# A change to a kernel

A Trainium2 kernel in raw Bass. Each change is traced through the code before it is run; then its result is given, and at the end why.

## The inputs

From the reference program:

~~~python
D_MODEL = 1024
BATCH = 1
SEQ = 512
DEPTH = 2
M_HEADS = 4
M_HEAD_DIM = 256
M_WIDTH = M_HEADS * M_HEAD_DIM
M_CHUNK = 128
CONV_WIDTH = 5
ATT_SLOTS = 8
ATT_HEAD_DIM = 64
ATT_PATTERNS = ((128, 1), (512, 4), (2048, 16))
N_PATTERNS = 3
ATT_HEADS = ATT_SLOTS * N_PATTERNS
ATT_WIDTH = ATT_HEADS * ATT_HEAD_DIM
ATT_OUT = ATT_SLOTS * ATT_HEAD_DIM
D_FF = -(-8 * D_MODEL // (3 * 256)) * 256
DN_ALPHA = (2 * DEPTH) ** 0.25
DN_BETA = (8 * DEPTH) ** -0.25
LN_EPS = 1e-5
NEG = -1e30
IN_SECTIONS = (2 * M_WIDTH, M_WIDTH, M_WIDTH, 4 * M_HEADS, 3 * ATT_WIDTH, 2 * D_MODEL)
N_IN = sum(IN_SECTIONS)
HEAD_DIM = 64
EPS = 1e-6
LRU_WIDTH = D_MODEL // 2
LRU_BLOCKS = 8
LRU_BLOCK = LRU_WIDTH // LRU_BLOCKS
LRU_CONV = 4
LRU_C = 8.0
SB_HEADS = 8
SB_WIDTH = SB_HEADS * HEAD_DIM
Q_BLOCK = 128
N_EVEN_SPLITS = 5
SWA_HEADS = D_MODEL // HEAD_DIM
SWA_KV_HEADS = 4
SWA_GROUP = SWA_HEADS // SWA_KV_HEADS
WINDOW = 128
D_FF_2 = 2816
FFN_CONV = 3
N_EVEN = (DEPTH + 1) // 2
def setup_inputs(seed=0):
    out = dict(first_inputs(seed))
    for name, value in second_inputs(seed + 1).items():
        if name != "x":
            out[name + "_2"] = value
    return out
def setup_inputs(seed=0):
    import zlib
    import numpy as np
    out = dict(_drawn_inputs(seed))
    spreads = {}
    factors = {'conv_w': 5.983,
     'conv_b': 64.0,
     'gn_w': 8.0,
     'b_ada': 5.513,
     'norm_mix_g_2': 8.0,
     'norm_ffn_g_2': 7.621,
     'ev_conv_b_2': 4.595,
     'ev_ba_2': 8.0,
     'ev_bx_2': 8.0,
     'ev_qn_g_2': 8.0,
     'ev_kn_g_2': 21.799,
     'od_qn_g_2': 24.319,
     'od_kn_g_2': 28.196,
     'od_sinks_2': 64.0,
     'ffn_conv_b_2': 8.0}
    for name, (base, spread) in spreads.items():
        noise = np.random.default_rng([zlib.crc32(name.encode()), seed]).standard_normal(out[name].shape)
        drawn = base * np.exp(spread * noise) if base else spread * noise
        out[name] = __import__('jax').numpy.asarray(drawn.astype(out[name].dtype))
    for name, factor in factors.items():
        out[name] = (out[name] * factor).astype(out[name].dtype)
    return out
~~~

## The kernel

This version passes the check below. Parts that the changes do not touch are left out, as marked.

~~~python
from contextlib import ExitStack
import numpy as np
import concourse.bass as bass
from concourse import mybir
from concourse.alu_op_type import AluOpType as ALU
F32 = mybir.dt.float32
F32R = mybir.dt.float32r
ACT = mybir.ActivationFunctionType
AX = mybir.AxisListType
S = 512
D = 1024
NT = D // 128
# ... lines 13 to 18 left out
SLOPES = [float(np.float32(2.0) ** np.float32(-8.0 * h / 24)) for h in range(1, 25)]
OFF = [0, 512, 896, 1152, 1280]
# ... lines 21 to 23 left out
BASE = 16512
ARENA = BASE + 112 * KB + 256
C_ID, C_ONE, C_TRI, C_ND1, C_ND2, C_GI = 0, 128, 256, 384, 512, 640
C_SEL = 672
NCONST = C_SEL + 512
def shape_constants():
# ... lines 30 to 43 left out
    nd0 = np.zeros((128, 1024), np.float32)
# ... lines 45 to 68 left out
class Null:
# ... lines 70 to 72 left out
    def rearrange(self, *_, **__):
        return self
    def bitcast(self, _):
        return self
    def unsqueeze(self, _):
        return self
    def to_broadcast(self, _):
        return self
# ... lines 81 to 85 left out
class Lane:
# ... lines 87 to 95 left out
    def wait_ge(self, sem, n):
        if n > self.past.get(sem, 0):
            self.past[sem] = n
            self.e.wait_ge(self.sems.get(sem), n)
    def prior(self):
        return self.name, self.count.get(self.name, 0)
    def af(self, o, i, f, *keys, **k):
        return self.e.activation(o, i, f, **k).then_inc(*self.done(*keys))
    def cp(self, o, i, *keys):
        if self.name == "act":
            return self.e.activation(o, i, ACT.Copy).then_inc(*self.done(*keys))
        return self.e.tensor_copy(o, i).then_inc(*self.done(*keys))
# ... lines 108 to 113 left out
    def stt(self, o, a, s, b, op0, op1, *keys):
        return self.e.scalar_tensor_tensor(out=o, in0=a, scalar=s, in1=b, op0=op0, op1=op1).then_inc(*self.done(*keys))
    def recip(self, o, i, *keys):
        return self.e.reciprocal(o, i).then_inc(*self.done(*keys))
    def red(self, o, i, op, *keys, **k):
        return self.e.tensor_reduce(o, i, AX.X, op, **k).then_inc(*self.done(*keys))
    def scan(self, o, a, b, init, op0, op1, *keys):
        return self.e.tensor_tensor_scan(o, a, b, init, op0, op1).then_inc(*self.done(*keys))
    def memset(self, o, x, *keys):
        return self.e.memset(o, x).then_inc(*self.done(*keys))
# ... lines 124 to 128 left out
    def mm(self, o, l, r, start, stop, *keys):
        m = self.e.matmul(o, l, r, start=start, stop=stop)
        return m.then_inc(*self.done(*keys)) if keys else m
    def tr(self, o, i, idn, *keys):
        m = self.e.transpose(o, i, idn)
        return m.then_inc(*self.done(*keys)) if keys else m
def program(nc, A, out, order):
# ... lines 136 to 142 left out
    def on(name, *key):
        return name, 0 if dry else known[name, key[0] if len(key) == 1 else key]
# ... lines 145 to 149 left out
    def ring(name, kb, n, width, dt=F32, base=ARENA):
        step = width * 4 / KB
        return [at(f"{name}{i}", kb + i * step, [128, width], dt, base) for i in range(n)]
# ... lines 153 to 158 left out
    CO = at("CO", 100, [128, NCONST], F32, BASE)
# ... lines 160 to 168 left out
    ST = at("ST", cb, [128, 3, 2, 4, 8], F32, BASE)
# ... lines 170 to 176 left out
    ident = CO[:, C_ID:C_ID + 128]
# ... lines 178 to 195 left out
    def bank(p, group, key, *emptied_by):
        b = group[turn.get(group, 0) % len(group)]
        turn[group] = turn.get(group, 0) + 1
        for name, k in bank_out.get(b, ()):
            p.wait_ge(*on(name, k))
        bank_out[b] = emptied_by
        bank_of[key] = b
        return PS[b]
    def ps(key):
        return PS[bank_of.get(key, 0)]
# ... lines 206 to 221 left out
    def sp_load(s, i):
        split, name, lay, k0, kn, c0, cw = chunks[i]
# ... lines 224 to 232 left out
    def act_split(a, upto):
        while fed["act"] < min(upto, len(chunks)):
            i = fed["act"]
            fed["act"] += 1
            if not chunks[i][0]:
                continue
            q, n = split_slot(i), chunks[i][4] * chunks[i][6]
            a.wait_ge(*landed(i))
            if q in free_after:
                a.wait_ge(*on("pe", "used", free_after[q]))
            free_after[q] = i
            a.cp(his[q][:, 0:n], raws[i % NRAW][:, 0:n], ("hi", i))
    def pool_split(g, upto):
        while fed["pool"] < min(upto, len(chunks)):
            i = fed["pool"]
            fed["pool"] += 1
            if not chunks[i][0]:
                continue
            q, n = split_slot(i), chunks[i][4] * chunks[i][6]
            g.wait_ge(*on("act", "hi", i))
            g.tt(los[q][:, 0:n], raws[i % NRAW][:, 0:n], his[q][:, 0:n].bitcast(F32), ALU.subtract, ("lo", i))
    def soon(*key):
        return lin_end[key] + 1 + AHEAD
    def pe_lin(p, jobs, KT, XH, XL, xw=None, group=LIN):
# ... lines 257 to 280 left out
    def pe_rows(p, key, name, lay, c0, blocks, group, emptied_by, XH, XL, xw, between=None):
        banks = [bank(p, group, key + (i,), emptied_by[i]) for i in range(len(blocks))]
        for k0 in range(0, NT, 2):
            i = take((True, name, lay, k0, 2, c0, 512))
            q = split_slot(i)
            p.wait_ge(*on("act", "hi", i))
            for kt in range(2):
                k = k0 + kt
                wh, wl = (x[q][:, kt * 512:(kt + 1) * 512] for x in (his, los))
                if xw:
                    p.wait_ge(*xw(k)[0])
                    p.wait_ge(*xw(k)[1])
                for b, ((cols, m), bk) in enumerate(zip(blocks, banks)):
                    o = bk[0:m, :]
                    p.mm(o, XH[:, k, cols], wh, k == 0, False)
                    if kt == 0 and b == 0:
                        p.wait_ge(*on("pool", "lo", i))
                    p.mm(o, XH[:, k, cols], wl, False, False)
                    end = kt == 1 and b == len(blocks) - 1
                    ks = ([("used", i)] if end else []) + ([key + (b,)] if k == NT - 1 else [])
                    p.mm(o, XL[:, k, cols], wh, False, k == NT - 1, *ks)
            lin_end[key + ("c", k0 // 2)] = i
            if between:
                between(k0 // 2)
    def unit_of(u):
        return u // 12, u % 12
    def pe_fill(p):
        u, n = divmod(fed["fill"], 5)
        fed["fill"] += 1
        if u >= 48:
            return
        blk, q = unit_of(u)
        if n < 4:
            ada_chunk[u, n] = take((False, ("w_ada", "ada_w_2")[blk // 2], blk % 2, 2 * n, 2, 512 * q, 512))
            return
        p.wait_ge(*on("dve", "acc", u))
        o = bank(p, ADA, ("adr", u), ("dve", ("ad", u)))
        for m in range(4):
            p.mm(o[:, m:m + 1], ACC[:, m * 128:(m + 1) * 128], onec, True, True, *([("adr", u)] if m == 3 else []))
    def dve_fill(v):
        u, n = divmod(fed["dfill"], 5)
        fed["dfill"] += 1
        if u >= 48:
            return
        blk, q = unit_of(u)
        if n < 4:
            i = ada_chunk[u, n]
            v.wait_ge(*landed(i))
            if u and n == 0:
                v.wait_ge(*on("pe", "adr", u - 1))
            if n == 0:
                v.wait_ge(*on("act", "cs", blk // 2))
            for kt in range(2):
                w = raws[i % NRAW][:, kt * 512:(kt + 1) * 512]
                k = CS[:, 8 * (blk // 2) + 2 * n + kt:8 * (blk // 2) + 2 * n + kt + 1]
                ks = [("acd", i)] if kt else []
                if n + kt == 0:
                    v.ts(ACC[:, :], w, k, None, ALU.mult, None)
                else:
                    v.wait_ge(*v.prior())
                    v.stt(ACC[:, :], w, k, ACC[:, :], ALU.mult, ALU.add, *ks, *([("acc", u)] if n == 3 and kt else []))
            return
        v.wait_ge(*on("pe", "adr", u))
        if blk > 1:
            v.wait_ge(*on("dve", "vt", "all"))
        v.tt(AD[:, blk, 4 * q:4 * q + 4], ps(("adr", u))[:, 0:4],
             vec("b_ada" if blk < 2 else "ada_b_2", blk % 2, 4 * q, 4), ALU.add, ("ad", u))
# ... lines 348 to 354 left out
    def vec_loads(s, some, sem):
        for name, nr, n in some:
            for i in range(n):
                a, _ = plan[(name, i)]
# ... lines 359 to 393 left out
        for _ in range(20):
            pe_fill(p)
        for kt in range(NT):
# ... lines 397 to 401 left out
    def dve_start(v):
# ... lines 403 to 431 left out
        for kt in range(NT + 1):
            if kt < NT:
                if kt > 1:
                    v.wait_ge(*on("act", "uh", "n0", kt - 2))
                    v.wait_ge(*on("dve", "ul", "n0", kt - 2))
# ... lines 437 to 453 left out
        for kt in range(NT):
# ... lines 455 to 481 left out
        for i, (vn, sc) in enumerate((("ev_qn_g_2", 0.125), ("ev_kn_g_2", 1.0),
                                      ("od_qn_g_2", 0.125), ("od_kn_g_2", 1.0))):
# ... lines 484 to 499 left out
    def lo_lane(nid, kt):
        return "pool" if nid != "n0" and kt in (1, 3, 5) else "dve"
# ... lines 502 to 509 left out
        for kt in (1, 3, 5):
# ... lines 511 to 515 left out
        for kt in range(NT):
# ... lines 517 to 523 left out
    def dve_norm_ln(v, nid, rid, g, b, keep, mod, scaled_before):
# ... lines 525 to 537 left out
        for kt in range(NT):
            v.wait_ge(*on("dve", "H", rid, kt))
            v.stt(H[:, kt, :], ps(("sum", rid))[:, :], -1.0 / D, H[:, kt, :], ALU.mult, ALU.add, ("Hc", nid, kt))
# ... lines 541 to 543 left out
        if not mod:
            for kt in range(NT):
                v.stt(H[:, kt, :], H[:, kt, :], g[:, kt:kt + 1], R[:, :], ALU.mult, ALU.mult)
                v.wait_ge(*v.prior())
                v.ts(H[:, kt, :], H[:, kt, :], keep, GB[:, kt:kt + 1], ALU.mult, ALU.add, ("Hn", kt))
            return
        for kt in range(NT + 1):
            if kt < NT:
                v.stt(H[:, kt, :], H[:, kt, :], g[:, kt:kt + 1], R[:, :], ALU.mult, ALU.mult)
                v.wait_ge(*v.prior())
                if kt > 1:
                    v.wait_ge(*on("act", "uh", nid, kt - 2))
                    v.wait_ge(*on(lo_lane(nid, kt - 2), "ul", nid, kt - 2))
                v.ts(sq[kt % 2][:, :], H[:, kt, :], S1[:, kt:kt + 1], B1[:, kt:kt + 1], ALU.mult, ALU.add, ("s", nid, kt))
            if kt:
                dve_lo(v, nid, kt - 1, sq)
    def act_norm_ln(a, nid, mod):
        sq, R = norm_tiles(nid)
        for kt in range(NT):
# ... lines 563 to 568 left out
        a.af(R[:, :], ps(("var", nid))[:, :], ACT.Sqrt, ("sd", nid), scale=1.0 / D, bias=EPS_LN)
# ... lines 570 to 577 left out
        for kt in range(NT):
            a.wait_ge(*on("dve", "s", nid, kt))
            a.cp(UH[:, kt, :], sq[kt % 2][:, :], ("uh", nid, kt))
    def act_scaled(a, nid, kt, keep):
        a.wait_ge(*on("dve", "gb", nid))
        a.wait_ge(*on("dve", "s", nid, kt))
        a.af(H[:, kt, :], H[:, kt, :], ACT.Identity, ("Hs", nid, kt), scale=keep, bias=GB[:, kt:kt + 1])
# ... lines 585 to 588 left out
    def dve_norm_rms(v, nid, g, mod):
# ... lines 590 to 592 left out
        v.ts(S1, ad(blk, jsc), 1.0, None, ALU.add, None)
# ... lines 594 to 598 left out
        for kt in range(NT + 1):
            if kt < NT:
                s = sq[kt % 2][:, :]
                if kt > 1:
                    v.wait_ge(*on("act", "uh", nid, kt - 2))
                    v.wait_ge(*on(lo_lane(nid, kt - 2), "ul", nid, kt - 2))
                v.tt(s, H[:, kt, :], R[:, :], ALU.mult)
                v.wait_ge(*v.prior())
                v.ts(s, s, S1[:, kt:kt + 1], ad(blk, jsh, kt, 1), ALU.mult, ALU.add, ("s", nid, kt))
            if kt:
                dve_lo(v, nid, kt - 1, sq)
    def act_norm_rms(a, nid, squares):
# ... lines 611 to 614 left out
        a.af(R[:, :], ps(b)[:, :], ACT.Sqrt, ("sd", nid), scale=1.0 / D, bias=EPS_RMS)
        for kt in range(NT):
            a.wait_ge(*on("dve", "s", nid, kt))
            a.cp(UH[:, kt, :], sq[kt % 2][:, :], ("uh", nid, kt))
    def sum_tiles(rid):
        if ("rsq", rid) not in tiles:
            tiles["rsq", rid] = ring("rsq", 88, 2, 512), at("rsum", 92, [128, S])
        return tiles["rsq", rid]
    def pe_residual(p, rid, name, lay, KT, XH, XL, xw, sums, emptied_by=None, fill=False):
        sq, part = sum_tiles(rid)
        for m in range(NT):
            if fill:
                pe_fill(p)
# ... lines 628 to 632 left out
        o = bank(p, AUX, ("sum", rid), emptied_by)
        p.wait_ge(*on("dve", "part", rid, NT - 2))
        p.mm(o[:, :], ones, part[:, :], True, False)
        if sums == "means":
            p.wait_ge(*on("dve", "H", rid, NT - 1))
            p.mm(o[:, :], ones, H[:, NT - 1, :], False, True, ("sum", rid))
        else:
            p.wait_ge(*on("act", "sq", rid, NT - 1))
            p.mm(o[:, :], ones, sq[(NT - 2) % 2][:, :], False, True, ("sum", rid))
    def dve_residual(v, rid, gate, sums, kept, fill=False):
        sq, part = sum_tiles(rid)
        for m in range(NT):
            if fill:
                dve_fill(v)
            v.wait_ge(*kept(m))
            v.wait_ge(*on("pe", (rid, m)))
            v.stt(H[:, m, :], ps((rid, m))[:, :], gate[:, m:m + 1], H[:, m, :], ALU.mult, ALU.add, ("H", rid, m))
            if sums == "means" and 0 < m < NT - 1:
                v.wait_ge(*v.prior())
                v.tt(part[:, :], H[:, 0, :] if m == 1 else part[:, :], H[:, m, :], ALU.add, ("part", rid, m))
            elif sums == "squares" and 0 < m < NT - 1:
                v.wait_ge(*v.prior())
                v.wait_ge(*on("act", "sq", rid, m))
                v.tt(part[:, :], part[:, :], sq[(m - 1) % 2][:, :], ALU.add, ("part", rid, m))
    def act_residual(a, rid, sums, chunks_to):
# ... lines 658 to 660 left out
        for m in range(NT):
            act_split(a, chunks_to(m))
# ... lines 663 to 665 left out
                a.wait_ge(*on("dve", "H", rid, m))
                a.af(part[:, :] if m == 0 else sq[(m - 1) % 2][:, :], H[:, m, :], ACT.Square, ("sq", rid, m))
            elif sums == "turned" and m:
                act_turned(a, rid, m - 1)
        if sums == "turned":
            act_turned(a, rid, NT - 1)
    OT = at("OT", 68, [128, 4, D], F32, BASE)
    stores = {3: (0, 4), 5: (4, 6), 6: (6, 7), 7: (7, 8)}
    def pe_turned(p, rid, kt):
        o = bank(p, AUX, ("ot", kt), ("act", ("ot", kt)))
        p.wait_ge(*on("dve", "H", rid, kt))
        for b in range(4):
            p.tr(o[:, b * 128:(b + 1) * 128], H[:, kt, b * 128:(b + 1) * 128], ident, *([("ot", kt)] if b == 3 else []))
    def act_turned(a, rid, kt):
        a.wait_ge(*on("pe", "ot", kt))
        a.cp(OT[:, :, kt * 128:(kt + 1) * 128], ps(("ot", kt))[:, :].rearrange("p (b f) -> p b f", b=4), ("ot", kt))
    def sp_store(s):
        dst = out[0].rearrange("(b p) d -> p b d", p=128)
        for kt in stores:
            c = slice(128 * stores[kt][0], 128 * stores[kt][1])
            s.wait_ge(*on("act", "ot", kt))
            s.dma(dst[:, :, c], OT[:, :, c], "out", "all")
        s.wait_ge(*on("out", "all"))
    att = []
# ... lines 690 to 699 stand in the diff
        return ([(slice(0, 64), 64)] + [(slice(64 + 128 * i, 192 + 128 * i), 128) for i in range(3)]
                + [(slice(448, 512), 64)])
    def p_jobs(g):
        if g:
# ... lines 704 to 799 stand in the diff
        T = att[lay]
        def qk(P, which):
            g = P // 4
# ... lines 803 to 809 stand in the diff
                return
# ... lines 811 to 816 stand in the diff
        if lay == 0:
# ... lines 818 to 905 stand in the diff
            for kd in range(2):
                o = bank(p, (4, 5, 6), ("tt", lay, g, kd), (v_lane(kd), ("RR", lay, g, kd)))
                for b in range(4):
                    p.tr(o[0:8, b * 128:(b + 1) * 128], ST[:, g, kd, b, :], ident,
                         *([("tt", lay, g, kd)] if b == 3 else []))
    def copy_sums(e, lay, kd):
        RR = att[lay]["RR"]
        for g in range(3):
            o = ps(("tt", lay, g, kd))
            e.wait_ge(*on("pe", "tt", lay, g, kd))
            src = o[0:8, :] if g == 0 else o[0:8, :].rearrange("p (r m) -> p r m", r=4)
            dst = RR[:, g, kd, :] if g == 0 else RR[:, g, kd, :].rearrange("p (m r) -> p r m", r=4)
            e.cp(dst, src, ("RR", lay, g, kd))
    def dve_weights_a(v, lay):
        RR, MI = att[lay]["RR"], att[lay]["MI"]
        for g in range(3):
            v.wait_ge(*on("act", "RR", lay, g, 0))
        v.tt(MI[:, 0, :], RR[:, 0, 0, :], RR[:, 1, 0, :], ALU.min)
        v.wait_ge(*v.prior())
        v.tt(MI[:, 0, :], MI[:, 0, :], RR[:, 2, 0, :], ALU.min)
        v.wait_ge(*v.prior())
        for g in range(3):
            v.tt(RR[:, g, 0, :], MI[:, 0, :], RR[:, g, 0, :], ALU.subtract, ("wd", lay, g))
    def act_weights(a, lay):
        RR = att[lay]["RR"]
        for g in range(3):
            a.wait_ge(*on("dve", "wd", lay, g))
            a.af(RR[:, g, 0, :], RR[:, g, 0, :], ACT.Exp, ("we", lay, g))
    def dve_weights_b(v, lay):
        RR, MI = att[lay]["RR"], att[lay]["MI"]
# ... lines 936 to 940 left out
        v.tt(MI[:, 1, :], RR[:, 0, 1, :], RR[:, 1, 1, :], ALU.add)
        v.wait_ge(*v.prior())
        v.tt(MI[:, 1, :], MI[:, 1, :], RR[:, 2, 1, :], ALU.add)
# ... lines 944 to 948 left out
    def pe_combine(p, lay, j):
        p.wait_ge(*on("dve", "ww", lay))
        for g in range(3):
            o = bank(p, (4, 5, 6), ("cb", lay, j, g), ("dve", ("cb", lay, j, g)))
            p.mm(o[:, :], CO[0:8, C_SEL + 128 * j:C_SEL + 128 * j + 128], att[lay]["RR"][:, g, 0, :], True, True,
                 ("cb", lay, j, g))
    def dve_combine(v, lay, j):
        T = att[lay]
        N = T["NUM"]
        for g in range(3):
            v.wait_ge(*on("pe", "cb", lay, j, g))
            v.wait_ge(*on("act", "NUM", lay, 4 * g + j))
            v.tt(N[:, g, j, :], N[:, g, j, :], ps(("cb", lay, j, g))[:, :], ALU.mult, ("cb", lay, j, g))
        v.wait_ge(*v.prior())
        v.tt(N[:, 0, j, :], N[:, 0, j, :], N[:, 1, j, :], ALU.add)
        v.wait_ge(*v.prior())
        v.tt(N[:, 0, j, :], N[:, 0, j, :], N[:, 2, j, :], ALU.add, ("yb", lay, j))
    def act_combine(a, lay, j):
        T = att[lay]
        a.wait_ge(*on("dve", "yb", lay, j))
        a.cp(T["YBH"][:, j, :], T["NUM"][:, 0, j, :], ("ybh", lay, j))
    def dve_combine_lo(v, lay, j):
        T = att[lay]
        v.wait_ge(*on("act", "ybh", lay, j))
        v.tt(T["YBL"][:, j, :], T["NUM"][:, 0, j, :], T["YBH"][:, j, :].bitcast(F32), ALU.subtract, ("ybl", lay, j))
    ml = []
    for _ in range(2):
        T = dict(VM=at("VM", 46, [128, 4, D]), G4=at("G4", 62, [4, 4, S]), Z16=at("Z16", 40, [128, S]),
                 ONE=at("ONE", 42, [4, S]), RT=at("RT", 86, [4, 4, S]), NR=at("NR", 86, [4, 2, S]),
                 mq=[at(f"mq{i}", 70 + 2 * i, [128, S]) for i in range(6)], YA=at("YA", 16, [128, NT, S]),
                 PD=[at("PF", 32, [128, 1280]), at("PB", 37, [128, 1280])],
                 xr=[at(f"xr{i}", 42 + 2 * i, [128, S]) for i in range(2)],
                 PX=[at("PX0", 82, [128, 384]), at("PX1", 94, [128, 384])],
# ... lines 982 to 987 left out
    BO = [0, 128, 384, 768]
    REV = [slice(0, S), slice(S - 1, None, -1)]
# ... lines 990 to 1001 left out
    def pe_item(p, lay, x):
# ... lines 1003 to 1005 left out
        if x[0] == "mq":
            _, h, i = x
            f0 = (2 * h, 2 * h + 1, 8 + 2 * h, 9 + 2 * h)[i]
            pe_lin(p, [(key, "w_in", lay, f0 * 128, ("dve", key))], NT, UH, UL)
        else:
            pe_lin(p, [(key, "w_in", lay, 3072 + 128 * x[1], ("act", key))], NT, UH, UL)
    def pe_mlstm(p, lay):
        T = ml[lay]
        pe_lin(p, [(("gt", lay), "w_in", lay, 4096, ("act", ("Z", lay)))], NT, UH, UL)
        pe_turn_sums(p, lay)
        for half in range(2):
            pe_rows(p, ("VM", lay, half), "w_in", lay, 2048 + 512 * half,
                    [(slice(128 * b, 128 * b + 128), 128) for b in range(4)], (0, 1, 2, 3),
                    [(v_lane(b), ("VM", lay, half, b)) for b in range(4)], UH, UL, None,
                    (lambda c: pe_combine(p, lay, c)) if half else None)
            if half == 0:
                p.wait_ge(*on("dve", "ge", lay))
                o = bank(p, (4, 5, 6), ("cl", lay), ("dve", ("cl", lay)))
                for r in range(4):
                    src = (T["G4"][:, 0, :], T["G4"][:, 2, :], T["RT"][:, 0, :], T["RT"][:, 1, :])[r]
                    for b in range(4):
                        p.tr(o[:, 16 * r + 4 * b:16 * r + 4 * b + 4], src[:, b * 128:(b + 1) * 128], CO[0:4, 0:4],
# ... lines 1028 to 1030 left out
        for it in range(5):
            h = it - 1
            for sub in range(4):
                if sub == 0:
                    for d in range(2):
                        if h >= 0:
                            p.wait_ge(*on("dve", "DT", lay, h, d))
                            o = bank(p, M_AUX, ("nb", lay, h, d), ("act", ("nb", lay, h, d)))
                            p.mm(o[:, :], ones, T["DT"][:, :, :].rearrange("p a b -> p (a b)"), True, True,
                                 ("nb", lay, h, d))
                        if it < 4:
                            p.wait_ge(*on("dve", "nt", lay))
                            o = bank(p, M_AUX, ("na", lay, it, d), ("act", ("na", lay, it, d)))
                            p.mm(o[:, :], CO[0:4, it:it + 1].to_broadcast([4, 128]), T["NR"][:, d, :], True, True,
                                 ("na", lay, it, d))
                if sub == 2 and h >= 0:
                    o = bank(p, M_AUX, ("hm", lay, h), ("dve", ("hm", lay, h)))
                    for v in range(2):
                        p.wait_ge(*on("dve", "hv", lay, h, v))
                        p.mm(o[:, :], ones, T["HV"][v][:, :], v == 0, v == 1, *([("hm", lay, h)] if v else []))
                if sub == 3 and h >= 0:
                    o = bank(p, M_AUX, ("hs", lay, h), ("act", ("hd", lay, h)))
# ... lines 1053 to 1064 left out
                if it < 4 and sub > 1:
                    d = sub - 2
                    p.wait_ge(*on("dve", "PD", lay, it, 3, d))
                    for b in range(4):
                        for half in range(2):
                            p.wait_ge(*on(v_lane(b), "VM", lay, half, b))
                    for v in range(2):
                        o = bank(p, M_NB, ("n", lay, it, d, v), ("dve", ("hx", lay, it, d, v)))
                        sbs = (0, 1, 2, 3) if d == 0 else (3, 2, 1, 0)
                        for i, sb in enumerate(sbs):
                            c0, c1, f = span(d, sb)
# ... lines 1076 to 1089 left out
    def act_mlstm(a, lay):
        T = ml[lay]
# ... lines 1092 to 1099 left out
        for half in range(2):
# ... lines 1101 to 1132 left out
        for it in range(5):
            h = it - 1
            for sub in range(4):
                if m_items(it, sub):
                    act_split(a, lin_end[m_item_key(lay, m_items(it, sub))] + AHEAD)
                if sub == 0:
                    if h >= 0:
                        a.wait_ge(*on("pe", "nb", lay, h, 0))
# ... lines 1141 to 1146 left out
                    if h >= 0:
                        a.wait_ge(*on("pe", "nb", lay, h, 1))
# ... lines 1149 to 1170 left out
    def act_weight_exps(a, lay, h, t):
        T = ml[lay]
        sb, d = divmod(t, 2)
        c0, c1, f = span(d, sb)
# ... lines 1175 to 1203 left out
    def dve_mlstm(v, lay):
        T = ml[lay]
# ... lines 1206 to 1246 left out
        def diagonal(h, t):
            sb, d = divmod(t, 2)
            c0, c1, _ = span(d, sb)
# ... lines 1250 to 1259 left out
        def decayed(h, t):
            sb, d = divmod(t, 2)
            c0, c1, f = span(d, sb)
# ... lines 1263 to 1271 left out
        for it in range(5):
            h = it - 1
            for sub in range(4):
                if sub == 0 and h >= 0:
                    for d in range(2):
                        if d:
                            v.wait_ge(*on("pe", "nb", lay, h, 0))
# ... lines 1279 to 1282 left out
                if sub == 1 and h >= 0:
                    for u in range(2):
                        x = T["xr"][u]
                        v.wait_ge(*on("act", "nb", lay, h, 0))
                        v.tt(T["HV"][u][:, :], ps(("n", lay, h, 0, u))[:, :], T["NB"][0][:, :], ALU.mult, ("hx", lay, h, 0, u))
                        v.wait_ge(*on("act", "nb", lay, h, 1))
# ... lines 1289 to 1292 left out
                if sub == 2 and h >= 0:
                    v.wait_ge(*on("pe", "hm", lay, h))
# ... lines 1295 to 1319 left out
    def pool_mlstm(g, lay):
        T = ml[lay]
        pool_split(g, soon("gt", lay))
        for half in range(2):
# ... lines 1324 to 1327 left out
        for it in range(4):
            for sub in range(4):
                if m_items(it, sub):
                    pool_split(g, lin_end[m_item_key(lay, m_items(it, sub))] + AHEAD)
                if sub < 2:
                    for t in range(4 * sub, 4 * sub + 4):
                        sb, d = divmod(t, 2)
                        c0, c1, _ = span(d, sb)
# ... lines 1336 to 1338 left out
                if sub == 1:
                    for d in range(2):
                        P, X = T["PD"][d], T["PX"][d]
                        c0, c1 = ((128, OFF[1]), (BO[3], BO[2]))[d]
# ... lines 1343 to 1351 left out
    for _ in range(2):
# ... lines 1353 to 1359 left out
        T, A = gt[lay], att[lay]
        def lin(key, name, c0, ev, KT, XH, XL, xw=None):
# ... lines 1362 to 1381 left out
    def act_gating(a, lay):
        T = gt[lay]
# ... lines 1384 to 1387 left out
        def branches(m):
            if m > 2:
                a.wait_ge(*on(even_lane(m - 3), "sl", lay, m - 3))
# ... lines 1391 to 1414 left out
        T = gt[lay]
# ... lines 1416 to 1418 left out
        T = gt[lay]
# ... lines 1420 to 1465 left out
    def pe_ffn(p, f, nid):
        T = ff[f]
        n1, n2, _ = T["names"]
# ... lines 1469 to 1480 left out
        T = ff[f]
# ... lines 1482 to 1498 left out
        T = ff[f]
# ... lines 1500 to 1502 left out
        T = ff[f]
# ... lines 1504 to 1557 left out
    def pe_even(p, nid):
        def lin(key, c0, ev, xw=None):
# ... lines 1560 to 1590 left out
        def scores(h):
            i, po = h // 2, 64 * (h % 2)
            if h == 0:
                for w in range(2):
                    for x in range(4):
                        p.wait_ge(*on("dve", "hk", "e", w, x))
            for kb in range(4):
                n = 512 - 128 * kb
                o = bank(p, (0, 1, 2), ("z", h, kb), ("dve", ("z", h, kb)))
                p.mm(o[:, 0:n], EV["QK"][po:po + 64, 4 + i, kb * 128:(kb + 1) * 128], EV["QK"][po:po + 64, i, kb * 128:512],
                     True, True, ("z", h, kb))
        scores(0)
        scores(1)
        for h in range(8):
            i, po = h // 2, 64 * (h % 2)
# ... lines 1606 to 1615 left out
            if h == 0:
                for b in range(4):
                    p.wait_ge(*on(v_lane(b), "EV", b))
            if h % 2 == 0:
                pv = bank(p, (6, 7), ("epv", i), ("dve", ("eyl", 4 + i)))
# ... lines 1621 to 1714 left out
                e.cp(EV["V"][:, b, :], ps(("EV", b))[:, :], ("EV", b))
    def dve_even(v):
# ... lines 1717 to 1760 left out
        def scores(h):
            z, sp = EV["zs"][h % 4], EV["sp"][h % 3]
            for kb in range(4):
                n = 512 - 128 * kb
                if h > 3:
                    v.wait_ge(*on("pe", "epv", h - 4))
                v.wait_ge(*on("pe", "z", h, kb))
                v.cp(z[:, OFF[kb]:OFF[kb] + n], ps(("z", h, kb))[:, 0:n], ("z", h, kb))
            v.wait_ge(*on("pool", "zm", h))
            if h > 2:
                v.wait_ge(*on("pe", "su", h - 3, 3))
            v.stt(sp[:, :], z[:, :], -1.0, z[:, :], ALU.mult, ALU.min, ("ab", h))
# ... lines 1773 to 1815 left out
    def pe_odd(p, nid):
        T = OD
# ... lines 1818 to 1844 left out
        for n in range(19):
# ... lines 1846 to 1851 left out
            if n < 16:
                i, po, kv = n // 2, 64 * (n % 2), n // 4
                p.wait_ge(*on("dve", "hk", "q", i // 4, i % 4))
                p.wait_ge(*on("kd", "all"))
                os = [bank(p, (0, 1), ("os", n, x), ("dve", ("os", n, x))) for x in range(2)]
                for b in range(4):
                    c0 = 256 * (b % 2)
                    p.mm(os[b // 2][:, c0:c0 + 256], T["QT"][po:po + 64, i, b * 128:(b + 1) * 128],
                         T["KD"][po:po + 64, kv, b * 128:b * 128 + 256], True, True, *([("os", n, b // 2)] if b % 2 else []))
            if 2 <= n < 18:
                m = n - 2
                sc = T["sx"][m % 3]
                for half in range(2):
                    o = bank(p, (2, 3), ("ot_", m, half), ("dve", ("opt", m, half)))
                    p.wait_ge(*on("dve", "on", m))
                    for x in range(1 if half == 0 else 0, 4):
                        c0 = 512 * half + 128 * x
                        p.tr(o[:, x * 128:(x + 1) * 128], sc[:, c0:c0 + 128], ident, *([("ot_", m, half)] if x == 3 else []))
            if n >= 3:
                m = n - 3
                i, po, kv, pt = m // 2, 64 * (m % 2), m // 4, T["pt"][m % 2]
                if m == 0:
                    for b in range(4):
                        p.wait_ge(*on(v_lane(b), "OV", b))
                if m % 2 == 0:
                    pv = bank(p, (6, 7), ("opv", i), ("dve", ("oyl", i)))
# ... lines 1878 to 1889 left out
        T = OD
# ... lines 1891 to 1905 left out
                a.cp(T["V"][:, b, :], ps(("OV", b))[:, 0:256], ("OV", b))
# ... lines 1907 to 1949 left out
    def dve_odd(v):
        T = OD
# ... lines 1952 to 1955 left out
                v.cp(T["V"][:, b, :], ps(("OV", b))[:, 0:256], ("OV", b))
        v.wait_ge(*on("pe", "OV", 3))
        v.cp(T["V"][:, 3, :], ps(("OV", 3))[:, 0:256], ("OV", 3))
# ... lines 1959 to 1962 left out
        for n in range(19):
            if n == 4:
                dve_head_scale(v, ("q", 1), [T["QT"][:, 4 + i, :] for i in range(4)], QG[:, 2:3])
            if n < 16:
# ... lines 1967 to 1971 left out
                for x in range(2):
                    c = slice(512 * x, 512 * x + 512)
                    v.wait_ge(*on("pe", "os", n, x))
                    v.tt(sc[:, c], ps(("os", n, x))[:, :], T["MK"][:, c], ALU.add, ("os", n, x))
# ... lines 1976 to 1999 left out
                    v.cp(T["pt"][m % 2][:, f:512 * half + 512], ps(("ot_", m, half))[:, f - 512 * half:512], ("opt", m, half))
# ... lines 2001 to 2021 left out
        for lay in range(2):
# ... lines 2023 to 2041 left out
    def scalar(e):
        a = Lane(e, "act", sems, count, at_)
        act_start(a)
        for lay in range(2):
            n = 2 * lay
            for kt in range(NT):
                a.wait_ge(*on("act", "uh", f"n{n}", kt))
                a.wait_ge(*on(lo_lane(f"n{n}", kt), "ul", f"n{n}", kt))
# ... lines 2050 to 2073 left out
        for lay in range(2):
# ... lines 2075 to 2104 left out
        for lay in range(2):
# ... lines 2106 to 2170 left out
~~~

## The check

Each version is built for the chip and then run in the instruction-level simulator with its race detector on. The run must end, and the outputs must be finite and agree with the reference within bounds. A version can fail by a data race, a semaphore race, a deadlock, NaN or inf, wrong values, a read of memory that it has not written, or a refusal by the build. The simulator fills memory that was never written with NaN and refuses most reads of bytes that still belong to an earlier tile.

## Change 1, to the kernel above

~~~diff
--- before.py
+++ after.py
@@ -690,10 +690,11 @@
     for _ in range(2):
         T = dict(YBH=at("YBH", 0, [128, 4, S], F32R), YBL=at("YBL", 8, [128, 4, S], F32R),
                  NUM=at("NUM", 16, [128, 3, 4, S]), VA=[at(f"VA{i}", 40 + 10 * i, [128, 5, 512]) for i in range(2)],
-                 qk=ring("qk", 60, 4, 640), sx=ring("sx", 70, 3, 1024), pt=ring("pt", 82, 2, 1024),
+                 qk=ring("qk", 60, 4, 640), sx=(ring("sxa", 24, 4, 1024), ring("sxb", 70, 4, 512)),
+                 pt=ring("pt", 82, 2, 1024),
                  ND0=at("ND0", 90, [128, 1024]), RR=at("RR", 70, [8, 3, 2, S]), MI=at("MI", 82, [8, 2, S]))
         att.append(T)
-    A_LIN, A_SC, A_TR, A_PV = (0, 1), (2, 3), (4, 5), (6,)
+    A_SC, A_PV = (2, 3, 4, 5), (6,)
     def v_blocks(g):
         if g:
             return [(slice(q, S, 4), 128) for q in range(4)]
@@ -704,96 +705,119 @@
             return [(b, 0, 128, b) for b in range(4)]
         return [(0, 64, 64, 0), (0, 128, 128, 1), (1, 0, 128, 1), (1, 128, 128, 2),
                 (2, 0, 128, 2), (2, 128, 128, 3), (3, 0, 128, 3), (3, 128, 64, 4)]
+    def halves(n):
+        return 2 if n < 8 else 1
+    def sx_tile(lay, n):
+        return att[lay]["sx"][0 if n < 8 else 1][n % 4]
     def qk_tile(P, which):
         g, j = divmod(P, 4)
         return 4112 + 1536 * which + g * 512 + j * 128
     def copy_lane(n, half):
-        return ("act", "dve")[(half + n % 2) % 2]
+        return ("act", "dve")[(half + n) % 2]
     def v_lane(i):
         return ("act", "dve")[i % 2]
     def pe_attention(p, lay, nid):
         T = att[lay]
         def v_rows(g, xw):
             bl = v_blocks(g)
-            pe_rows(p, ("V", lay, g), "w_in", lay, 4112 + 3072 + g * 512, bl, (0, 1, 2, 3) if g else (0, 1, 2, 3, 4),
+            pe_rows(p, ("V", lay, g), "w_in", lay, 4112 + 3072 + g * 512, bl, (0, 1, 4, 5) if g else (0, 1, 2, 3, 4),
                     [(v_lane(i), ("VA", lay, g, i)) for i in range(len(bl))], UH, UL, xw)
         def qk(P, which):
             pe_lin(p, [(("qk", lay, P, which), "w_in", lay, qk_tile(P, which), ("act", ("qk", lay, P, which)))],
                    NT, UH, UL)
+        def scores(P):
+            W = 256 if P < 4 else 128
+            q, k = T["qk"][2 * (P % 2)], T["qk"][2 * (P % 2) + 1]
+            for w in range(2):
+                p.wait_ge(*on("act", "qk", lay, P, w))
+            if P == 0:
+                p.wait_ge(*on("pool", "pad", lay))
+            for half in range(halves(2 * P)):
+                os = [bank(p, A_SC, ("sc", lay, 2 * P + x, half), ("dve", ("sc", lay, 2 * P + x, half))) for x in range(2)]
+                for i in range(512 // W):
+                    b = half * 512 // W + i
+                    for x in range(2):
+                        h = slice(64 * x, 64 * x + 64)
+                        p.mm(os[x][:, i * W:(i + 1) * W], q[h, b * 128:(b + 1) * 128], k[h, b * 128:b * 128 + W], True, True,
+                             *([("sc", lay, 2 * P + x, half)] if (i + 1) * W == 512 else []))
+        def turns(P):
+            W = 256 if P < 4 else 128
+            jobs = p_jobs(P // 4)
+            for n in (2 * P, 2 * P + 1):
+                p.wait_ge(*on("act", "ex", lay, n))
+                for half in range(halves(n)):
+                    o = bank(p, A_SC, ("tr", lay, n, half), (copy_lane(n, half), ("pt", lay, n, half)))
+                    for i in range(4):
+                        b, c0, w, _ = jobs[4 * half + i]
+                        p.tr(o[0:w, i * 128:(i + 1) * 128], sx_tile(lay, n)[:, b * W + c0:b * W + c0 + w], ident,
+                             *([("tr", lay, n, half)] if i == 3 else []))
+        def values(P):
+            g = P // 4
+            jobs = p_jobs(g)
+            for n in (2 * P, 2 * P + 1):
+                for half in range(halves(n)):
+                    p.wait_ge(*on(copy_lane(n, half), "pt", lay, n, half))
+            if P % 4 == 0:
+                for i in range(len(v_blocks(g))):
+                    p.wait_ge(*on(v_lane(i), "VA", lay, g, i))
+            o = bank(p, A_PV, ("pv", lay, P), ("act", ("NUM", lay, P)))
+            for i, (b, _, _, vb) in enumerate(jobs):
+                for x in range(2):
+                    h = 2 * (P % 4) + x
+                    p.mm(o[64 * x:64 * x + 64, b * 128:(b + 1) * 128], T["VA"][g % 2][:, vb, h * 64:(h + 1) * 64],
+                         T["pt"][x][:, i * 128:(i + 1) * 128], g > 0 or i % 2 == 0, g > 0 or i % 2 == 1,
+                         *([("pv", lay, P)] if x and i == len(jobs) - 1 else []))
         v_rows(0, xu(nid))
         if lay == 0:
             pe_vectors(p)
         qk(0, 0)
         qk(0, 1)
-        for n in range(26):
-            g, h = divmod(n, 8)
-            if n % 8 == 5 and g < 2:
-                v_rows(g + 1, None)
-            if n < 22:
-                qk(n // 2 + 1, n % 2)
-            if n < 24:
-                W, po, P = 256 if g == 0 else 128, 64 * (n % 2), n // 2
-                q, k = T["qk"][2 * (P % 2)], T["qk"][2 * (P % 2) + 1]
-                for w in range(2):
-                    p.wait_ge(*on("act", "qk", lay, P, w))
-                if g == 0:
-                    p.wait_ge(*on("pool", "pad", lay))
-                nb = 2 if g == 0 else 1
-                os = [bank(p, A_SC, ("sc", lay, n, i), ("dve", ("sc", lay, n, i))) for i in range(nb)]
-                for b in range(4):
-                    c0 = b * W % 512
-                    p.mm(os[b * W // 512][:, c0:c0 + W], q[po:po + 64, b * 128:(b + 1) * 128],
-                         k[po:po + 64, b * 128:b * 128 + W], True, True,
-                         *([("sc", lay, n, b * W // 512)] if (b + 1) * W % 512 == 0 else []))
-            if 0 < n < 25:
-                m = n - 1
-                gm, sc = m // 8, T["sx"][m % 3]
-                W = 256 if gm == 0 else 128
-                p.wait_ge(*on("act", "ex", lay, m))
-                jobs = p_jobs(gm)
-                for half in range(len(jobs) // 4):
-                    o = bank(p, A_TR, ("tr", lay, m, half), (copy_lane(m, half), ("pt", lay, m, half)))
-                    for i in range(4):
-                        b, c0, w, _ = jobs[4 * half + i]
-                        p.tr(o[0:w, i * 128:(i + 1) * 128], sc[:, b * W + c0:b * W + c0 + w], ident,
-                             *([("tr", lay, m, half)] if i == 3 else []))
-            if n > 1:
-                m = n - 2
-                gm, hm, pt = m // 8, m % 8, T["pt"][m % 2]
-                jobs = p_jobs(gm)
-                for half in range(len(jobs) // 4):
-                    p.wait_ge(*on(copy_lane(m, half), "pt", lay, m, half))
-                if m % 8 == 0:
-                    for i in range(len(v_blocks(gm))):
-                        p.wait_ge(*on(v_lane(i), "VA", lay, gm, i))
-                if m % 2 == 0:
-                    pv = bank(p, A_PV, ("pv", lay, m // 2), ("act", ("NUM", lay, m // 2)))
-                po = 64 * (m % 2)
-                for i, (b, c0, w, vb) in enumerate(jobs):
-                    p.mm(pv[po:po + 64, b * 128:(b + 1) * 128], T["VA"][gm % 2][0:w, vb, hm * 64:(hm + 1) * 64],
-                         pt[0:w, i * 128:(i + 1) * 128], gm > 0 or i % 2 == 0, gm > 0 or i % 2 == 1,
-                         *([("pv", lay, m)] if i == len(jobs) - 1 else []))
-            pe_fill(p)
-    def copy_pt(e, lay, m, half):
+        for P in range(14):
+            if P < 11:
+                qk(P + 1, 0)
+            if P < 12:
+                scores(P)
+            if P > 1:
+                values(P - 2)
+            if P < 13:
+                pe_fill(p)
+            if P in (4, 8):
+                v_rows(P // 4, None)
+            if P < 11:
+                qk(P + 1, 1)
+            if 0 < P < 13:
+                turns(P - 1)
+            if P < 13:
+                pe_fill(p)
+    def copy_pt(e, lay, n, half):
         T = att[lay]
-        pt, o = T["pt"][m % 2], ps(("tr", lay, m, half))
-        if m > 1:
-            e.wait_ge(*on("pe", "pv", lay, m - 2))
-        e.wait_ge(*on("pe", "tr", lay, m, half))
+        pt, o = T["pt"][n % 2], ps(("tr", lay, n, half))
+        if n > 1:
+            e.wait_ge(*on("pe", "pv", lay, n // 2 - 1))
+        else:
+            e.wait_ge(*on("pool", "ppad", lay))
+        e.wait_ge(*on("pe", "tr", lay, n, half))
         c = 512 * half
-        if m // 8:
-            e.cp(pt[:, 0:512], o[:, :], ("pt", lay, m, half))
+        if n > 7:
+            e.cp(pt[:, 0:512], o[:, :], ("pt", lay, n, half))
         elif half == 0:
             e.cp(pt[0:64, c:c + 128], o[0:64, 0:128])
-            e.cp(pt[:, c + 128:c + 512], o[:, 128:512], ("pt", lay, m, half))
+            e.cp(pt[:, c + 128:c + 512], o[:, 128:512], ("pt", lay, n, half))
         else:
             e.cp(pt[0:64, c + 384:c + 512], o[0:64, 384:512])
-            e.cp(pt[:, c:c + 384], o[:, 0:384], ("pt", lay, m, half))
+            e.cp(pt[:, c:c + 384], o[:, 0:384], ("pt", lay, n, half))
+    def copy_pair(e, lay, P):
+        for n in (2 * P, 2 * P + 1):
+            for half in range(halves(n)):
+                if copy_lane(n, half) == e.name:
+                    copy_pt(e, lay, n, half)
     def copy_v(e, lay, g):
         for i, (_, m) in enumerate(v_blocks(g)):
             if v_lane(i) == e.name:
-                if g == 2:
-                    e.wait_ge(*on("pe", "pv", lay, 7))
+                if g == 0:
+                    e.wait_ge(*on("pool", "vpad", lay))
+                elif g == 2:
+                    e.wait_ge(*on("pe", "pv", lay, 3))
                 e.wait_ge(*on("pe", "V", lay, g, i))
                 e.cp(att[lay]["VA"][g % 2][0:m, i, :], ps(("V", lay, g, i))[0:m, :], ("VA", lay, g, i))
     def act_attention(a, lay, scaled):
@@ -803,7 +827,7 @@
             act_split(a, soon("qk", lay, P, which))
             t, o = T["qk"][2 * (P % 2) + which], ps(("qk", lay, P, which))
             if P > 1:
-                a.wait_ge(*on("pe", "sc", lay, 2 * P - 3, 1 if 2 * P - 3 < 8 else 0))
+                a.wait_ge(*on("pe", "sc", lay, 2 * P - 3, halves(2 * P - 3) - 1))
             a.wait_ge(*on("pe", "qk", lay, P, which))
             if which and g == 0:
                 a.cp(t[:, 64:576], o[:, :], ("qk", lay, P, which))
@@ -811,6 +835,21 @@
             src = o[:, :] if g == 0 else o[:, :].rearrange("p (m r) -> p r m", r=4)
             dst = t[:, 0:512] if g == 0 else t[:, 0:512].rearrange("p (r m) -> p r m", r=4)
             a.af(dst, src, ACT.Copy, ("qk", lay, P, which), scale=1.0 if which else 0.125)
+        def exps(n):
+            g, h = divmod(n, 8)
+            sc, W = sx_tile(lay, n), 256 if g == 0 else 128
+            a.wait_ge(*on("dve", "mx", lay, n))
+            for b in range(4):
+                a.af(sc[:, b * W:(b + 1) * W], sc[:, b * W:(b + 1) * W], ACT.Exp, *([("ex", lay, n)] if b == 3 else []),
+                     bias=ST[:, g, 0, b, h:h + 1], accum_out=ST[:, g, 1, b, h:h + 1])
+        def num(P):
+            g, j = divmod(P, 4)
+            o, d = ps(("pv", lay, P)), T["NUM"][:, g, j, :]
+            a.wait_ge(*on("pe", "pv", lay, P))
+            if g == 0:
+                a.cp(d, o[:, :], ("NUM", lay, P))
+            else:
+                a.cp(d.rearrange("p (m r) -> p r m", r=4), o[:, :].rearrange("p (r m) -> p r m", r=4), ("NUM", lay, P))
         for c in range(4):
             act_split(a, soon("V", lay, 0, "c", c))
         copy_v(a, lay, 0)
@@ -818,88 +857,91 @@
             act_vectors(a)
         qk(0, 0)
         qk(0, 1)
-        for n in range(26):
-            g = n // 8
-            if n % 8 == 5 and g < 2:
+        for P in range(14):
+            if P > 1:
+                copy_pair(a, lay, P - 2)
+            if P < 11:
+                qk(P + 1, 0)
+            if P in (4, 8):
                 for c in range(4):
-                    act_split(a, soon("V", lay, g + 1, "c", c))
-                copy_v(a, lay, g + 1)
-            if n < 22:
-                qk(n // 2 + 1, n % 2)
-            if 0 < n < 25:
-                for half in range(len(p_jobs((n - 1) // 8)) // 4):
-                    if copy_lane(n - 1, half) == "act":
-                        copy_pt(a, lay, n - 1, half)
-            if n < 24:
-                h, sc, W = n % 8, T["sx"][n % 3], 256 if g == 0 else 128
-                a.wait_ge(*on("dve", "mx", lay, n))
-                for b in range(4):
-                    a.af(sc[:, b * W:(b + 1) * W], sc[:, b * W:(b + 1) * W], ACT.Exp,
-                         *([("ex", lay, n)] if b == 3 else []),
-                         bias=ST[:, g, 0, b, h:h + 1], accum_out=ST[:, g, 1, b, h:h + 1])
-            if n > 1 and n % 2:
-                P = (n - 2) // 2
-                g2, j = divmod(P, 4)
-                o, d = ps(("pv", lay, P)), T["NUM"][:, g2, j, :]
-                a.wait_ge(*on("pe", "pv", lay, n - 2))
-                if g2 == 0:
-                    a.cp(d, o[:, :], ("NUM", lay, P))
-                else:
-                    a.cp(d.rearrange("p (m r) -> p r m", r=4), o[:, :].rearrange("p (r m) -> p r m", r=4),
-                         ("NUM", lay, P))
-            if scaled and 2 <= n < 2 + NT:
-                scaled(n - 2)
+                    act_split(a, soon("V", lay, P // 4, "c", c))
+            if P < 12:
+                exps(2 * P)
+                exps(2 * P + 1)
+            if P > 1:
+                num(P - 2)
+            if P in (4, 8):
+                copy_v(a, lay, P // 4)
+            if P < 11:
+                qk(P + 1, 1)
+            if scaled and P < NT:
+                scaled(P)
     def dve_attention(v, lay):
         T = att[lay]
         copy_v(v, lay, 0)
         if lay == 0:
             dve_vectors(v)
-        for n in range(26):
+        def scores(n):
             g, h = divmod(n, 8)
-            if n % 8 == 5 and g < 2:
-                copy_v(v, lay, g + 1)
-            if n == 1 and lay == 0:
+            sc, W, sl = sx_tile(lay, n), 256 if g == 0 else 128, SLOPES[n]
+            if n > 3:
+                v.wait_ge(*on("pe", "tr", lay, n - 4, halves(n - 4) - 1))
+            if n == 0:
+                v.wait_ge(*on("nd0", "lay", lay))
+            if g == 0:
+                for i in range(2):
+                    c = slice(512 * i, 512 * i + 512)
+                    v.wait_ge(*on("pe", "sc", lay, n, i))
+                    v.stt(sc[:, c], T["ND0"][:, c], sl, ps(("sc", lay, n, i))[:, :], ALU.mult, ALU.add, ("sc", lay, n, i))
+            else:
+                c = C_ND1 if g == 1 else C_ND2
+                v.wait_ge(*on("pe", "sc", lay, n, 0))
+                v.stt(sc[:, 0:512].rearrange("p (b w) -> p b w", b=4),
+                      CO[:, c:c + 128].unsqueeze(1).to_broadcast([128, 4, 128]), sl,
+                      ps(("sc", lay, n, 0))[:, :].rearrange("p (b w) -> p b w", b=4), ALU.mult, ALU.add,
+                      ("sc", lay, n, 0))
+            v.wait_ge(*v.prior())
+            v.red(ST[:, g, 0, :, h], sc[:, 0:4 * W].rearrange("p (b w) -> p b w", b=4), ALU.max, ("mx", lay, n), negate=True)
+        for P in range(14):
+            if P > 1:
+                copy_pair(v, lay, P - 2)
+            if P == 1 and lay == 0:
                 dve_decay(v)
-            if n < 24:
-                sc, W, sl = T["sx"][n % 3], 256 if g == 0 else 128, SLOPES[n]
-                if n > 2:
-                    v.wait_ge(*on("pe", "tr", lay, n - 3, 1 if n - 3 < 8 else 0))
-                if n == 0:
-                    v.wait_ge(*on("nd0", "lay", lay))
-                if g == 0:
-                    for i in range(2):
-                        c = slice(512 * i, 512 * i + 512)
-                        v.wait_ge(*on("pe", "sc", lay, n, i))
-                        v.stt(sc[:, c], T["ND0"][:, c], sl, ps(("sc", lay, n, i))[:, :], ALU.mult, ALU.add,
-                              ("sc", lay, n, i))
-                else:
-                    c = C_ND1 if g == 1 else C_ND2
-                    v.wait_ge(*on("pe", "sc", lay, n, 0))
-                    v.stt(sc[:, 0:512].rearrange("p (b w) -> p b w", b=4),
-                          CO[:, c:c + 128].unsqueeze(1).to_broadcast([128, 4, 128]), sl,
-                          ps(("sc", lay, n, 0))[:, :].rearrange("p (b w) -> p b w", b=4), ALU.mult, ALU.add,
-                          ("sc", lay, n, 0))
-                v.wait_ge(*v.prior())
-                v.red(ST[:, g, 0, :, h], sc[:, 0:4 * W].rearrange("p (b w) -> p b w", b=4), ALU.max, ("mx", lay, n),
-                      negate=True)
-            if 0 < n < 25:
-                for half in range(len(p_jobs((n - 1) // 8)) // 4):
-                    if copy_lane(n - 1, half) == "dve":
-                        copy_pt(v, lay, n - 1, half)
-            dve_fill(v)
+            if P < 12:
+                scores(2 * P)
+                scores(2 * P + 1)
+            if P < 13:
+                dve_fill(v)
+            if P in (4, 8):
+                copy_v(v, lay, P // 4)
+            if P < 13:
+                dve_fill(v)
     def pool_attention(g_, lay, nid, after):
         T = att[lay]
         g_.wait_ge(*after)
         for i in (1, 3):
             g_.memset(T["qk"][i][:, 0:64], 0.0)
-            g_.memset(T["qk"][i][:, 576:640], 0.0, ("pad", lay))
+        g_.memset(T["qk"][1][:, 576:640], 0.0)
+        g_.memset(T["qk"][3][:, 576:640], 0.0, ("pad", lay))
         for c in range(4):
             pool_split(g_, soon("V", lay, 0, "c", c))
-        for n in range(22):
-            if n % 8 == 5 and n < 16:
+        for kt in range(NT):
+            g_.wait_ge(*on(lo_lane(nid, kt), "ul", nid, kt))
+        g_.wait_ge(*g_.prior())
+        for x in range(2):
+            g_.memset(T["pt"][x][64:128, 0:128], 0.0)
+            g_.memset(T["pt"][x][64:128, 896:1024], 0.0, ("ppad", lay))
+        for i in (0, 4):
+            g_.memset(T["VA"][0][64:128, i, :], 0.0, ("vpad", lay))
+        g_.wait_ge(*g_.prior())
+        for w in range(2):
+            pool_split(g_, soon("qk", lay, 0, w))
+        for P in range(11):
+            pool_split(g_, soon("qk", lay, P + 1, 0))
+            if P in (4, 8):
                 for c in range(4):
-                    pool_split(g_, soon("V", lay, n // 8 + 1, "c", c))
-            pool_split(g_, soon("qk", lay, n // 2 + 1, n % 2))
+                    pool_split(g_, soon("V", lay, P // 4, "c", c))
+            pool_split(g_, soon("qk", lay, P + 1, 1))
     def pe_turn_sums(p, lay):
         p.wait_ge(*on("act", "ex", lay, 23))
         for g in range(3):
~~~

### Trace

1. The hunks, in order.
   - Tiles: `sx` becomes `sxa` (24 KB, 4 x 4 KB) and `sxb` (70 KB, 4 x 2 KB). `A_SC` becomes banks 2-5, `A_PV` stays bank 6, `A_LIN` and `A_TR` go.
   - Helpers: `halves`, `sx_tile` and a new `copy_lane` formula.
   - PE attention: 14 pair trips with `scores`, `turns` and `values`. V groups 1 and 2 use banks (0,1,4,5). The `pv` key is now per pair.
   - `copy_pt`, `copy_pair`, `copy_v`: new waits on `ppad`, `vpad` and `pv`.
   - ACT and DVE: the same loop over P, with `exps`, `num` and `scores(n)`.
   - Pool: zero memsets of parts of `pt` and `VA0`, a wait on every `ul`, and a pair loop for `pool_split`.

2. Bytes. `NUM` is [128,3,4,512] fp32, 24 KB at 16: group 0 takes 16-24, group 1 takes 24-32, group 2 takes 32-40. `sxa` takes 24-40, under groups 1 and 2. `sxb` takes 70-78, where old `sx` took 70-82. No top address grows. Does `num` overwrite a live `sxa`? The last `sxa` user is n = 7, transposed by `turns(3)` in PE trip 4. The first write above 24 KB is `num(4)` in ACT trip 6, after `a.wait_ge(*on("pe", "pv", lay, P))` with P = 4. PE issues `values(4)` in trip 6, and the Trainium skill states that matmuls complete in program order. `turns(3)` itself waited for `ex` 7, which waited for `mx` 7. Every `sxa` access is therefore ordered before `num(4)`.

3. First use of `sxa`. `scores(0)` on DVE writes 24-28 KB after waiting for `sc` 0 on PE. PE reaches `sc` 0 only after all of `v_rows(0, xu(nid))`, hence after the norm's high and low parts, and in layer 0 after `pe_vectors`. Printed earlier users of this range on PE and the norm lanes are thus ordered.

4. `sx` reuse. DVE waits for `("tr", lay, n - 4, halves(n - 4) - 1)`. For n = 4 this is half 1 of n = 0, in the same tile. For n = 8 the wait is harmless. For n = 12 it is half 0 of n = 8, again the same `sxb` tile. Closed.

5. Score matmuls. In group 0, W = 256; half 0 gives b = 0,1 and half 1 gives b = 2,3, as `half * 512 // W + i`. Each half uses two banks, one per head, so row tiles 0-63 and 64-127 write different banks. The skill warns about different row tiles in one bank; here x = 0 and x = 1 never share one. The increment sits on the last matmul of each bank. In groups 1 and 2, one half has four blocks of 128.

6. Bank rotation. Group 0 scores fill banks 2-5 and `turns` fills all four again. In group 0, trip P: `scores(P)` waits for the copies of pair P-2, first on ACT and DVE in trip P. Those copies need `tr` P-2 (PE trip P-1) and `pv` P-3 (PE trip P-1). `turns(P-1)` needs `ex` P-1 from ACT trip P-1 and, in group 0, DVE's `sc` P. `values(P-2)` needs bank 6 emptied by `num(P-3)`, in ACT trip P-1. No cycle appears. Last trip, P = 13: `copy_pair(11)`, `values(11)` and `num(11)` all exist.

7. V rows at P = 4. PE order is `qk(5,0)`, `scores(4)`, `values(2)`, fill, `v_rows(1)`, `qk(5,1)`, `turns(3)`. ACT order is `copy_pair(2)`, `qk(5,0)`, V splits, `exps`, `num(2)`, `copy_v(1)`, `qk(5,1)`. Could ACT stall in the V splits waiting for PE's `used`? PE reaches `v_rows` needing only `copy_pair(2)`, `num(1)` and `qk(5,0)`; ACT has already issued its share. DVE runs scores, then a fill, then `copy_v`, without needing `exps(8)`. Then `turns(3)` waits for banks 4 and 5 from the V copies, which do not depend on it. P = 8 has the same order. Slot counts and `AHEAD` are left out, but the order of `take` matches the order of both split loops.

8. Fills. PE and DVE each make 26 calls, as before. A transposing fill (n == 4) on PE needs DVE's preceding fill. If it is PE's second fill of a trip, DVE's first came after `scores`, which PE had issued. If it is the first, DVE's partner fill was in the trip before. Closed.

9. Full-height `values`. It drops `0:w`, so rows 64-127 need defined data. Jobs 0 and 7 have w = 64, at `pt` columns 0:128 and 896:1024; Pool zeroes `[64:128, 0:128]` and `[64:128, 896:1024]` of both tiles. V blocks 0 and 4 have 64 rows in group 0; Pool zeroes exactly `VA0[64:128, 0]` and `[.., 4]`. The copies write only rows 0:64 there, so the zeros survive through n = 7. Group 1 rewrites columns 0:512 in full, and group 2 V has 128 rows. No NaN reaches the product.

10. Order of the zeros. `copy_pt` for n = 0,1 waits for `ppad`; both lanes take part (n = 0: ACT half 0, DVE half 1). `copy_v` for g = 0 waits for `vpad`. PE waits for those copies. `vpad` and `ppad` are recorded twice, like the former `pad`; `done` is left out, so which increment the name denotes is not printed. Pool reaches the memsets after splits that ACT issues before `copy_v`, and PE's V matmuls do not wait for `vpad`. No deadlock.

11. Do the memsets hit live bytes? `pt` is 82-90 and `rsq` is 88-92. Pool waits for every `ul`, which follows R and hence the residual sum, then for its own prior work. The place of the staged vectors that `pe_vectors` reads is left out. If it were 82-90 the memset would race, but nothing printed says so.

12. PSUM accumulation. `o[64 * x:64 * x + 64, ...]` interleaves x = 0 and x = 1 in one bank, each with start on even i. The skill gives the clear as the bank times the written 32-partition quadrants: x = 0 clears quadrants 0-1, x = 1 clears 2-3. Within one x, block b is finished (i even, then odd) before the next start. The other x's clear cannot drop the partial sum. The two column tiles may share a bank, and K = 128 for both avoids row tiles.

13. Reuse waits. `copy_pt` waits for `pv` at n // 2 - 1, the last reader of that `pt`. `copy_v` for g = 2 waits for `pv` 3, the last reader of group 0's `VA0`. `qk` reuse waits for `sc` 2P-3, pair P-2's odd head. Act `scaled` runs for P < 8, eight times. An omitted line naming the old `pv` numbers 12-23 would break, but none printed does.

14. Weighing. No fault follows from the printed lines. The riskiest access is `sxa` under `NUM`, closed by the `pv` wait in `num`; next are the early Pool memsets of `pt`, whose closure for the staged vectors depends on lines left out. The forecast is a pass.

Verdict before the run: it passes the check (chance of passing: 75 in 100).

### Result

The version passed the check. It also gave the right result on a Trainium2 chip.

## Why change 1 passed

A near version failed with a data race:

~~~text
RaceCondition: Single-core race (core 0)
WRITE(pt1_1_95) without proper synchronization with prior op READ(nrm0_5_16736) which is DVE instruction #71, but this WRITE is only synchronized with DVE instructions through #65.
Prior Instruction I-20540 : DVE TensorTensor wait:S[act_done]>=18 out=[dt.float32r@UL_1_64_set+1024:[[4096, 128], [1, 512]]] in=[dt.float32@nrm0_5_16736_set:[[512, 128], [1, 512]], dt.float32@UH_1_63_set+1024:[[4096, 128], [1, 512]]] op=AluOpType.subtract  update:S[dve_done]++1
Current Instruction I-24970 :  PL Memset out=[dt.float32@pt1_1_95_set+66432:[[1024, 64], [1, 128]]] mode=Const constant=0  update:S[pool_done]++1
~~~

From that version to this one:

~~~diff
--- before.py
+++ after.py
@@ -795,6 +795,6 @@
         if n > 1:
             e.wait_ge(*on("pe", "pv", lay, n // 2 - 1))
-        elif half == 0:
-            e.wait_ge(*on("pool", "pad", lay))
+        else:
+            e.wait_ge(*on("pool", "ppad", lay))
         e.wait_ge(*on("pe", "tr", lay, n, half))
         c = 512 * half
@@ -816,5 +816,5 @@
             if v_lane(i) == e.name:
                 if g == 0:
-                    e.wait_ge(*on("pool", "pad", lay))
+                    e.wait_ge(*on("pool", "vpad", lay))
                 elif g == 2:
                     e.wait_ge(*on("pe", "pv", lay, 3))
@@ -922,14 +922,17 @@
         for i in (1, 3):
             g_.memset(T["qk"][i][:, 0:64], 0.0)
-            g_.memset(T["qk"][i][:, 576:640], 0.0)
+        g_.memset(T["qk"][1][:, 576:640], 0.0)
+        g_.memset(T["qk"][3][:, 576:640], 0.0, ("pad", lay))
+        for c in range(4):
+            pool_split(g_, soon("V", lay, 0, "c", c))
+        for kt in range(NT):
+            g_.wait_ge(*on(lo_lane(nid, kt), "ul", nid, kt))
         g_.wait_ge(*g_.prior())
         for x in range(2):
             g_.memset(T["pt"][x][64:128, 0:128], 0.0)
-            g_.memset(T["pt"][x][64:128, 896:1024], 0.0)
+            g_.memset(T["pt"][x][64:128, 896:1024], 0.0, ("ppad", lay))
         for i in (0, 4):
-            g_.memset(T["VA"][0][64:128, i, :], 0.0, ("pad", lay))
+            g_.memset(T["VA"][0][64:128, i, :], 0.0, ("vpad", lay))
         g_.wait_ge(*g_.prior())
-        for c in range(4):
-            pool_split(g_, soon("V", lay, 0, "c", c))
         for w in range(2):
             pool_split(g_, soon("qk", lay, 0, w))
~~~

The easiest place to break is the new set of Pool memsets that zero `pt[64:128, 0:128]` and `pt[64:128, 896:1024]`. `pt` starts at 82 KB and holds two 4 KB tiles. The message shows that `pt1` shares bytes with `nrm0_5`, a norm scratch tile that a DVE subtract reads while writing `UL`.

In the near version the memsets of `pt` come after only the `after` wait, the `qk` pads and `g_.wait_ge(*g_.prior())`. The message says Pool was then synchronized with DVE only through #65, while the reader is #71: the memset could overwrite a tile still being subtracted.

This version keeps it right with `g_.wait_ge(*on(lo_lane(nid, kt), "ul", nid, kt))` for every `kt`, placed before those memsets. Each `ul` is the completion of such a subtract, on DVE or on Pool itself, so every read of the scratch is done before the zeros land.

The first V splits also move ahead of the memsets, so that they do not wait behind the norm's end. The pads are named separately: `ppad` releases `copy_pt` in either half, `vpad` releases group 0 of `copy_v`, and the `qk` `pad` still gates the scores.

The trace in hindsight. The forecast was right. Step 11 met the deciding access and named the `ul` waits, but by way of `rsq` at 88-92; the message names `nrm0_5`, the norm's own scratch, as the tile under `pt1`. Its doubt about the staged vectors of `pe_vectors` rested on left-out lines; the clean run settles it for the simulator.

Step 14 put the risk on `sxa` under `NUM` first; the near run failed at the `pt` memsets, which it ranked "next".

Step 7 left slot counts and `AHEAD` open, and step 10 the twice-recorded keys, since `done` is left out; the pass shows no deadlock or race from either in this program. Step 13's doubt about old `pv` numbers is settled as well.

To carry over. When a change adds early memsets into a tile that overlays another phase's scratch, check that the memset's engine waits for the completion of the last reader of that scratch, on every lane that reads it, and that each consumer waits for the memset's own key, for that of a later memset of its engine, or for work that itself waited for such a key.
